# A change to a kernel

A Trainium2 kernel in Tile. Each change is traced through the code before it is run; then its result is given, and at the end why.

## The inputs

From the reference program:

~~~python
D_MODEL = 1024
BATCH = 1
SEQ = 256
DEPTH = 1
GRID_W = 64
NA_HEADS = 8
NA_HEAD_DIM = 64
NA_WIN_ROWS_MAX = 8
NA_WIN_COLS = 16
NA_WIDTH = NA_HEADS * NA_HEAD_DIM
MLA_HEADS = 8
MLA_Q_RANK = 256
MLA_KV_RANK = 128
MLA_NOPE_DIM = 64
MLA_ROPE_DIM = 32
MLA_V_DIM = 64
MLA_QK_DIM = MLA_NOPE_DIM + MLA_ROPE_DIM
MLA_WIDTH = MLA_HEADS * MLA_V_DIM
ROPE_THETA = 10000.0
ATTN_BLOCK = 128
IN_SPLITS = (NA_WIDTH, NA_WIDTH, NA_WIDTH, MLA_Q_RANK, MLA_KV_RANK, MLA_ROPE_DIM, D_MODEL, D_MODEL)
IN_COLS = 3 * NA_WIDTH + MLA_Q_RANK + MLA_KV_RANK + MLA_ROPE_DIM + 2 * D_MODEL
N_EXPERTS = 64
TOP_K = 8
N_GROUPS = 8
TOPK_GROUPS = 4
EXPERT_FF = 256
SHARED_FF = 256
ROUTED_SCALE = 2.5
MOE_CHUNK = 128
EPS = 1e-6
NEG_BIG = -1e30
DEPTH_2 = 2
CTX_LEN = 256
CHUNK = 128
A_HEADS = 4
A_HEAD_DIM = 128
A_W = A_HEADS * A_HEAD_DIM
B_GROUPS = 4
B_GROUP_DIM = 128
B_W = B_GROUPS * B_GROUP_DIM
AB_IN = 3 * A_W + 2 * B_W
AB_OUT = A_W + B_W
C_HEADS = 16
C_KV_HEADS = 4
C_HEAD_DIM = 64
def setup_inputs(seed=0):
    out = dict(first_inputs(seed))
    for name, value in second_inputs(seed + 1).items():
        if name != "x":
            out[name + "_2"] = value
    return out
def setup_inputs(seed=0):
    import zlib
    import numpy as np
    out = dict(_drawn_inputs(seed))
    spreads = {}
    factors = {'g_norm1': 8.0,
     'g_na_q': 8.0,
     'g_na_k': 8.0,
     'na_rpb': 8.0,
     'g_q_lat': 8.0,
     'w_uq': 3.748,
     'g_kv_lat': 8.0,
     'g_mla_q': 8.0,
     'g_mla_k': 8.0,
     'ctx_2': 4.189,
     'norm_g_2': 7.477,
     'ada_b_2': 3.0,
     'v_norm_g_2': 8.0,
     'spatial_b_2': 8.0,
     'sink_logit_2': 8.0,
     'final_g_2': 2.884}
    for name, (base, spread) in spreads.items():
        noise = np.random.default_rng([zlib.crc32(name.encode()), seed]).standard_normal(out[name].shape)
        drawn = base * np.exp(spread * noise) if base else spread * noise
        out[name] = __import__('jax').numpy.asarray(drawn.astype(out[name].dtype))
    for name, factor in factors.items():
        out[name] = (out[name] * factor).astype(out[name].dtype)
    return out
~~~

## The kernel

This version passes the check below. Parts that the changes do not touch are left out, as marked.

~~~python
import math
from contextlib import ExitStack
import numpy as np
import concourse.bass as bass
import concourse.tile as tile
from concourse import mybir
from concourse._compat import with_exitstack
F = mybir.dt.float32
R = mybir.dt.float32r
I32 = mybir.dt.int32
BF = mybir.dt.bfloat16
AF = mybir.ActivationFunctionType
OP = mybir.AluOpType
AX = mybir.AxisListType.X
PSUM = bass.MemoryType.PSUM
# ... lines 16 to 21 left out
C_ID, C_TRI, C_ONE, C_IOTA, C_INVF, C_REV, C_COL, C_END = 0, 128, 256, 384, 640, 656, 720, 722
@with_exitstack
def kernel_body(ctx: ExitStack, tc: tile.TileContext, A, out, dbg=None):
    nc = tc.nc
    V, S, G, T = nc.vector, nc.scalar, nc.gpsimd, nc.tensor
    ctx.enter_context(tc.manual_schedule())
    def dump(name, ap):
        if dbg is not None and name in dbg:
            nc.sync.dma_start(dbg[name], ap)
    const = ctx.enter_context(tc.tile_pool(name="const", bufs=1))
    small = ctx.enter_context(tc.tile_pool(name="small", bufs=2))
    ring = ctx.enter_context(tc.tile_pool(name="ring", bufs=8))
    hlp = [ctx.enter_context(tc.tile_pool(name=f"hlp{i}", bufs=1)) for i in range(3)]
    psum = ctx.enter_context(tc.tile_pool(name="psum", bufs=6, space=PSUM))
    psbg = ctx.enter_context(tc.tile_pool(name="psbg", bufs=2, space=PSUM))
    dram = ctx.enter_context(tc.tile_pool(name="dram", bufs=1, space=bass.MemoryType.DRAM))
    def bank(shape, name="ps", pool=None):
        n = 1
        for s in shape[1:]:
            n *= s
        t = (pool or psum).tile([128, 512], F, name=name, tag="ps")
        v = t[:shape[0], :n]
        if len(shape) == 3:
            v = v.rearrange("p (a b) -> p a b", b=shape[2])
        elif len(shape) == 4:
            v = v.rearrange("p (a b c) -> p a b c", b=shape[2], c=shape[3])
        return v
    def mm(o, l, r, start, stop):
        T.matmul(o, l, r, start=start, stop=stop)
    def mm3(o, l, r, start, stop):
        mm(o, l[0], r[0], start, False)
        mm(o, l[0], r[1], False, False)
        mm(o, l[1], r[0], False, stop)
    def kp(w2):
        return w2.rearrange("(k p) n -> p k n", p=128)
# ... lines 57 to 59 left out
    def raw_tile():
        turns_.append(turns_.pop(0))
        return turns_[-1]() if turns_[-1] else ring.tile([128, 2048], F, name="w", tag="w")
    line = [0, 1, 2]
    def hl_tile():
        line.append(line.pop(0))
        return hlp[line[-1]].tile([128, 2, 1024], R, name="hl", tag="hl")
    def load(view, dims):
        t = raw_tile()
        n = 1
        for d in dims:
            n *= d
        v = t[:, :n]
        if len(dims) == 2:
            v = v.rearrange("p (k n) -> p k n", n=dims[1])
        nc.sync.dma_start(v, view)
        return v
# ... lines 77 to 80 left out
        V.tensor_scalar(x, ss, mean, EPS, op0=OP.mult, op1=OP.add)
        V.tensor_scalar(o.bitcast(I32), x.bitcast(I32), -0.5, 1597463007.0, op0=OP.mult, op1=OP.add)
        V.tensor_scalar(h, x, -0.5, None, op0=OP.mult)
        for _ in range(3):
# ... lines 85 to 87 left out
    def rsqrt1(ss, mean, first=None):
# ... lines 89 to 96 left out
        for _ in range(3):
# ... lines 98 to 102 left out
    def split(hi, lo, src, eng=None):
        S.copy(hi, src)
        (eng or V).tensor_tensor(lo, src, hi.bitcast(F), OP.subtract)
    def hl_unit(raw, pool=None):
        k, n = raw.shape[1], raw.shape[2]
        t = (pool.tile([128, 2, 1024], R, name="hl", tag="hl") if pool else hl_tile())[:, :, :k * n].rearrange("p h (k n) -> p h k n", n=n)
        lo_turn[0] += 1
        split(t[:, 0], t[:, 1], raw, G if pool_share[0] and lo_turn[0] % pool_share[0] == 0 else V)
        return t[:, 0], t[:, 1]
# ... lines 112 to 114 left out
    class Dense:
        def __init__(self, bufs=3, ahead=2):
            self.bufs, self.ahead, self.live = bufs, ahead, 0
            self.todo, self.ready = [], []
        def nat(self, act, w3, c0, w, evac, plan=None):
            nk = w3.shape[1]
            plan = plan or PLAIN[:nk // 2]
            job = {}
            def prep(q):
                u, s = q // 2, q % 2
                if s == 0:
                    job["raw"] = load(w3[:, 4 * u:4 * u + 4, c0:c0 + w], (4, w))
                job[q] = hl_unit(job["raw"][:, 2 * s:2 * s + 2])
            def run(parts):
                if "ps" not in job:
                    job["ps"] = [bank([128, 512], "ps_d") for _ in range(2)]
                done = []
                for q, t in parts:
                    hl = job[q]
                    for k in range(2):
                        kk = 2 * q + k
                        mm3(job["ps"][t][:, :w], [a[:, kk, 128 * t:128 * t + 128] for a in act],
                            (hl[0][:, k], hl[1][:, k]), kk == 0, kk == nk - 1)
                    if q == nk // 2 - 1:
                        done.append(t)
                    if (q, t) == max((x for st in plan for x in st if x[0] == q), key=lambda x: order_of[x]):
                        self.live -= 1
                        del job[q]
                for t in done:
                    evac(t, c0, w, job["ps"][t][:, :w])
            order_of = {x: i for i, x in enumerate(x for st in plan for x in st)}
            seen = set()
            for parts in plan:
                new = [q for q, _ in parts if q not in seen]
                seen.update(new)
                q = new[0] if new else None
                self.todo.append((q is not None and (lambda q=q: prep(q)), lambda parts=parts: run(parts)))
        def tr(self, act, w3, c0, evac):
            job = {}
            def prep(cb):
                if cb == 0:
                    job["raw"] = load(w3[:, :, c0:c0 + 256], (8, 256))
                job[cb] = hl_unit(job["raw"][:, :, 128 * cb:128 * cb + 128])
            def run(cb):
                if cb == 0:
                    job["ps"] = bank([128, 2, 256], "ps_dt")
                hl = job.pop(cb)
                self.live -= 1
                for k in range(8):
                    mm3(job["ps"][:, cb], (hl[0][:, k], hl[1][:, k]), (act[0][:, k], act[1][:, k]), k == 0, k == 7)
                if cb == 1:
                    evac(c0, job["ps"])
            for cb in range(2):
                self.todo.append((lambda cb=cb: prep(cb), lambda cb=cb: run(cb)))
        def fill(self, n):
            while self.todo and len(self.ready) < n:
                prep, run = self.todo[0]
                if prep:
                    if self.live == self.bufs:
                        return
                    prep()
                    self.live += 1
                self.todo.pop(0)
                self.ready.append(run)
        def step(self, n=1):
            for _ in range(n):
                self.fill(self.ahead)
                if not self.ready:
                    return
                run = self.ready.pop(0)
                self.fill(self.ahead)
                run()
        def flush(self):
            while self.todo or self.ready:
                self.step()
    def rms_r(x, junk):
        ss = small.tile([128, 2], F, name="ss_row")
        for t in range(2):
            S.activation(junk, x[:, t], AF.Square, accum_out=ss[:, t:t + 1])
        r = small.tile([128, 2], F, name="r_row")
        rsqrt(r, ss, 2, 1.0 / 1024)
        return r
    def norm_rows(x, xn, junk=None):
# ... lines 198 to 221 stand in the diff
        V.tensor_scalar(xn, x, rsqrt1(ss, 1.0 / 1024), None, op0=OP.mult)
    def turn_tile(xn, t, a, b, hl, tmp, qs=(0, 1), pk=False):
        for q in qs:
            ps = bank([128, 4, 128], "ps_t")
            f = tmp().rearrange("p (a b) -> p a b", b=128)
            for kk in range(4):
                k = 4 * q + kk
                T.transpose(ps[:, kk], xn[:, k::8] if pk else xn[:, 128 * k:128 * k + 128], ident)
            for kk in range(4):
                k = 4 * q + kk
                S.activation(f[:, kk], ps[:, kk], AF.Identity, scale=a[:, k:k + 1], bias=b[:, k:k + 1])
            hi, lo = [x[:, 4 * q:4 * q + 4, 128 * t:128 * t + 128] for x in hl]
            V.tensor_copy(hi, f)
            V.tensor_sub(lo, f, hi.bitcast(F))
    def hl_tiles(pool, k, name):
        return [pool.tile([128, k, 256], R, name=name + "h"), pool.tile([128, k, 256], R, name=name + "l")]
    def spread(d):
        ps = bank([128, 512], "ps_ex")
        mm(ps, cst[:, C_ONE:C_ONE + 128], d, True, True)
        return ps
    hab = ctx.enter_context(tc.tile_pool(name="hab", bufs=1, side="right"))
    def hab_tile():
        return hab.tile([128, 2, 2048], R, name="hab", tag="hab")
    moe = ExitStack()
    mw1 = moe.enter_context(tc.tile_pool(name="mw1", bufs=1, side="right"))
# ... lines 247 to 269 stand in the diff
            nc.gpsimd.dma_start(gvec[24 + i:25 + i, 64 * h:64 * h + 64], A[n])
    rows(nc.gpsimd, gvec, 26, A["g_q_lat"].rearrange("o (k p) -> (o k) p", p=128))
    for i, n in enumerate(("g_kv_lat", "g_mla_q", "g_mla_k")):
        rows(nc.gpsimd, gvec, 28 + i, A[n])
    g_n2 = fw.tile([128, 8], F, name="g_n2")
# ... lines 275 to 286 stand in the diff
    def small_vectors():
        ps = bank([128, 64], "ps_vec")
        T.transpose(ps, gvec, ident[:64, :64])
        V.tensor_copy(gv, ps)
        V.scalar_tensor_tensor(gv[:, 24:25], gv[:, 24:25], 64 ** -0.5, gv[:, 25:26], op0=OP.mult, op1=OP.mult)
        V.scalar_tensor_tensor(gv[:, 29:30], gv[:, 29:30], 96 ** -0.5, gv[:, 30:31], op0=OP.mult, op1=OP.mult)
    g_l = [gv[:, 8:16], gv[:, 16:24]]
    w_ada, ada2 = A["w_ada"][0], A["ada_w_2"]
    cols, rowd = {}, {}
    def gate_rows(n, cond, t):
        nc.gpsimd.dma_start(t, rowd[n, cond].rearrange("a b -> (a b)").rearrange("(o d) -> o d", o=1).to_broadcast([128, 1024]))
    parts_1 = ("shift1", "scale1", "gate1", "shift2", "scale2", "gate2")
    def ada_group(names, which, sums=None):
        ps = bank([128, 512], "ps_ada", psbg)
        one = len(names) == 1
        nk = 1 if sums is not None else 4 if one else 8
# ... lines 303 to 309 left out
        for g in range(4):
            i, c = (idx[g // 2], 256 * (g % 2)) if one else (idx[g], 0)
            mm(ps[32 * g:32 * g + 32, :nb], ident[0:24, i:i + 1].to_broadcast([24, 32]), b_ada[:, c:c + nb], True, False)
        for k in range(nk):
            if which == 0:
                c0 = 1024 * parts_1.index(names[0])
                w = sums if sums is not None else load(w_ada[128 * k:128 * k + 128, c0:c0 + 2048], (2048,))
            elif one:
                w = load(ada2[0, 256 * k:256 * k + 256, 2048:3072].rearrange("(k p) n -> p k n", p=128), (2, 1024))
                w = w.rearrange("p k n -> p (k n)")
            else:
                l = int(names[0][-1])
                w = load(ada2[l, 128 * k:128 * k + 128, 0:2048], (2048,))
            for j in range(2 if one else 1):
                for g in range(4):
                    s = cT[:, which, 2 * k + j if one else k] if sums is None else cst[:, C_ONE:C_ONE + 32]
# ... lines 326 to 329 left out
        m = fw.tile([128, 512], F, name="m_ada")
        V.tensor_copy(m[:, :nb], ps[:, :nb])
        for v, n in enumerate(names):
            if n == "gate1":
                V.tensor_scalar(m[64 * v:64 * v + 64], m[64 * v:64 * v + 64], 0.5, None, op0=OP.mult)
            if n.startswith("gate"):
# ... lines 336 to 339 left out
                cols[n] = None
# ... lines 341 to 343 left out
        pt = bank([128, 4, 128], "ps_col", psum)
        for c in range(4):
            T.transpose(pt[:, c], m[:, 128 * c:128 * c + 128], ident)
        for v, n in enumerate(names):
            if n.startswith("gate"):
                continue
            t = const.tile([128, 2, 8], F, name=n)
            conds = range(1 + which)
            for cond in conds:
                src = pt.rearrange("p c (q g z) -> p q g z c", q=2, g=2)[:, v, :, cond]
                V.tensor_copy(t[:, cond].rearrange("p (h c) -> p h c", c=4), src)
            if n in ("shift2", "scale2"):
                pt2 = bank([128, 8], "ps_col", psum)
                for k in range(8):
                    for g in range(2):
                        r = 64 * v + 32 * g
# ... lines 360 to 366 stand in the diff
        yield
    class Ada:
# ... lines 369 to 375 stand in the diff
        def step(self, n=1):
            for _ in range(n):
                while self.q:
                    try:
                        next(self.q[0])
                        self.done += 1
                        break
                    except StopIteration:
                        self.q.pop(0)
        def until(self, name):
            while name not in cols:
                self.step()
        def last(self, n):
            self.step(sum(9 if len(x) == 2 else 4 for x, _ in self.names) - self.done - n)
    def weighed(a, w, s, first, by):
        o = a if first else w
        if by is S:
            S.activation(o, w, AF.Copy, scale=s)
# ... lines 394 to 397 left out
    def by_pool(a):
        for k in range(8):
            w = load(w_ada[128 * k:128 * k + 128, 4096:6144], (2048,))
            for h in range(2):
                c = slice(1024 * h, 1024 * h + 1024)
                weighed(a[:, c], w[:, c], cT[:, 0, k, 0:1], k == 0, S)
                yield
        yield from ada_group(("scale2", "gate2"), 0, a)
    def gate_later(pool, gate):
        a = pool.tile([128, 1024], F, name="gsum")
        nc.scalar.dma_start(a, A["ada_b_2"][1:2, 2048:3072].to_broadcast([128, 1024]))
        for _ in range(4):
            yield
        S.activation(a, a, AF.Copy, scale=1.0 / 128)
        for k in range(8):
            if k % 2 == 0:
                w = load(ada2[1, 128 * k:128 * k + 256, 2048:3072].rearrange("(k p) n -> p k n", p=128), (2, 1024))
            weighed(a, w[:, k % 2], cond2[:, k:k + 1], False, G)
            for _ in range(2):
                yield
        for h in range(2):
            S.copy(gate[:, 512 * h:512 * h + 512], spread(a[:, 512 * h:512 * h + 512]))
            yield
    ada = Ada()
    beat = [0]
    def tick():
        i = beat[0]
        beat[0] += 1
        ada.step(int(BY_T[i]))
        for _ in range(int(BY_G[i])):
            next(lane, None)
    w_c = kp(A["w_in_c_2"][0])
# ... lines 430 to 444 left out
    def mixer(D, hook, pool, wk, hT, head):
        w_ab = kp(A["w_in_ab_2"][0])
# ... lines 447 to 451 left out
        def ev_v(t, c0, w, ps):
            S.activation(v[:, t], ps, AF.Identity, accum_out=st_v[:, 0, t:t + 1])
        def ev_xb(t, c0, w, ps):
            S.copy(xb[:, t], ps)
# ... lines 456 to 467 left out
        D.nat(hT, w_ab, 1536, 512, ev_xb)
        for c0 in (2048, 2304):
            D.tr(hT, w_ab, c0, ev_gb)
        for c0 in (1024, 1280):
            D.tr(hT, w_ab, c0, ev_ga)
        for c0 in (0, 256):
            D.tr(hT, w_ab, c0, ev_u)
        def step(n):
            for _ in range(n):
                D.step()
                hook["beat"]()
# ... lines 479 to 484 left out
        w_o = kp(A["w_out_ab_2"][0])
        D.nat(yT, w_o, 0, 512, residual(wk, X, gb))
        D.nat(yT, w_o, 512, 512, residual(wk, X, gb, V), TRAIL)
# ... lines 488 to 508 left out
        def four_a(g):
# ... lines 510 to 513 left out
            S.copy(af[g], ps)
# ... lines 515 to 544 left out
        step(4)
        return D, late_pool
    def residual(wk, x, gate, eng=None, then=None):
        def f(t, c0, w, ps):
            tmp = wk.tile([128, 512], F, name="tmp")
            V.tensor_tensor(tmp, ps, gate[:, c0:c0 + w], OP.mult)
            (eng or G).tensor_tensor(x[:, t, c0:c0 + w], x[:, t, c0:c0 + w], tmp, OP.add)
            if then:
                then(t)
        return f
    f1 = ExitStack()
    hT = hab_tile().rearrange("p h (k n) -> p h k n", n=256)
# ... lines 557 to 577 stand in the diff
        def nat(self, act, w3, c0, w, evac):
            nk, job = w3.shape[1], {}
            def run(u, hl):
                if u == 0:
                    job["ps"] = [bank([128, 512], "ps_b", psbg) for _ in range(2)]
                for t in range(2):
                    for k in range(2):
                        mm3(job["ps"][t][:, :w], [a[:, 2 * u + k, 128 * t:128 * t + 128] for a in act],
                            (hl[0][:, k], hl[1][:, k]), u == 0 and k == 0, 2 * u + k == nk - 1)
                if 2 * u + 2 == nk:
                    for t in range(2):
                        evac(t, c0, w, job["ps"][t][:, :w])
            for u in range(nk // 2):
                self.add(w3[:, 4 * (u // 2):4 * (u // 2) + 4, c0:c0 + w], (4, w), slice(2 * (u % 2), 2 * (u % 2) + 2),
                         lambda hl, u=u: run(u, hl))
        def tr(self, act, w3, c0, evac):
            job = {}
            def run(u, hl):
                if u == 0:
                    job["ps"] = [bank([128, 256], "ps_bt", psbg) for _ in range(2)]
                for c in range(2):
                    for k in range(4):
                        mm3(job["ps"][c], [x[:, k, 128 * c:128 * c + 128] for x in hl], [a[:, 4 * u + k] for a in act],
                            u == 0 and k == 0, u == 1 and k == 3)
                if u == 1:
                    for c in range(2):
                        evac(c0 // 128 + c, job["ps"][c])
            for u in range(2):
                self.add(w3[:, :, c0:c0 + 256], (8, 256), slice(4 * u, 4 * u + 4), lambda hl, u=u: run(u, hl))
        def add(self, view, dims, rows, run):
            self.items.append((len(self.dense), 2.6))
            self.dense.append([view, dims, rows, run])
        def call(self, f, cost=1.0):
            self.items.append((f, cost))
        def left(self, keep):
            return sum(c for _, c in self.items[:-keep])
        def split(self, n, pool=None):
            while self.cut < min(n, len(self.dense)):
                view, dims, rows, run = self.dense[self.cut]
                if self.cut % 2 == 0:
                    self.raw = load(view, dims)
                self.dense[self.cut] = (hl_unit(self.raw[:, rows], pool), run)
                self.cut += 1
        def step(self, n=1):
            for _ in range(n):
                if not self.items:
                    return
                i = self.items.pop(0)[0]
                if callable(i):
                    i()
                    continue
                self.split(i + 1 + i % 2)
                hl, run = self.dense[i]
                self.dense[i] = None
                run(hl)
                self.split(i + 2 + i % 2)
# ... lines 634 to 636 left out
    def twice(x):
        x = x.rearrange("p (h x) -> p h x", x=64)
        return x.unsqueeze(2).to_broadcast([128, x.shape[1], 2, 64])
    def shared_items(B, ps):
        sa_ = vcat[:, 0:2]
        raw = []
        def act():
            S.activation(sa_, ps[0], AF.Silu)
            V.tensor_tensor(sa_, sa_, ps[1], OP.mult)
            raw.append(load(kp(A["w_sh_down"][0]), (2, 1024)))
        def dn(n, t):
            p = bank([128, 512], "ps_b", psbg)
            for j in range(2):
                mm(p, sa_[:, j, 128 * t:128 * t + 128], raw[0][:, j, 512 * n:512 * n + 512], j == 0, j == 1)
            c = slice(512 * n, 512 * n + 512)
            ys = mw.tile([128, 512], F, name="ys", bufs=1)
            V.tensor_tensor(ys, p, g2[:, c], OP.mult)
            V.tensor_add(X[:, t, c], X[:, t, c], ys)
# ... lines 655 to 658 left out
    def context_stream(B, rooms):
        w_ab, w_o = kp(A["w_in_ab_2"][0]), kp(A["w_out_ab_2"][0])
# ... lines 661 to 664 left out
        st = {}
        class Pool:
            def tile(self, *a, **k):
                return rooms[0].tile(*a, **k)
# ... lines 669 to 675 left out
        def norm(l):
# ... lines 677 to 680 left out
            def turn(k2):
# ... lines 682 to 707 left out
        def four(i):
            fc = st["fc"]
            if i > 0:
                pf = bank([128, 256], "ps_f2", psbg)
                spectrum(pf, fc, st["af"])
                mirrored(y[:, 3 + i], pf, st["g"][:, i - 1])
            if i < 4:
                ps = bank([128, 256], "ps_f", psbg)
# ... lines 716 to 718 left out
                S.copy(st["af"], ps)
        B.call(four_in)
        B.nat(h, w_ab, 1536, 512, ev_xb)
        for c0 in (2048, 2304):
# ... lines 723 to 725 left out
        def ev_v(t, c0, w, ps):
            if t == 0:
                st["sum"] = small.tile([128, 2, 2], F, name="sum_v")
            S.activation(half("v")[:, t], ps, AF.Identity, accum_out=st["sum"][:, 0, t:t + 1])
# ... lines 730 to 747 left out
        def space():
            for h2 in range(2):
                ps = bank([128, 2, 256], "ps_sv", psbg)
# ... lines 751 to 762 left out
        B.nat(h, w_ab, 512, 512, ev_v)
        B.call(ln)
        for c0 in (1024, 1280):
            B.tr(h, w_ab, c0, ev_g)
        B.call(space, 2.0)
        for c0 in (0, 256):
# ... lines 769 to 782 left out
        B.nat(h, w_o, 0, 512, ev_o)
        B.nat(h, w_o, 512, 512, ev_o)
        norm(1)
        def ev_kc(t, c0, w, ps):
            V.tensor_copy(kc[:, t], ps[:, 0:256])
            S.copy(vcat[:, t], ps[:, 256:512])
        B.nat(h, w_c, 1024, 512, ev_kc)
    def xt_tile(pool, n=2048):
        return pool.tile([128, n], F, name="xt", bufs=1)
    sa = ExitStack()
    pa = sa.enter_context(tc.tile_pool(name="pa", bufs=1))
# ... lines 794 to 799 left out
    with ExitStack() as s1:
        p1 = s1.enter_context(tc.tile_pool(name="p1", bufs=1))
        wk = s1.enter_context(tc.tile_pool(name="wk_a", bufs=2))
        qk = xt_tile(mw1).rearrange("p (i t n) -> p i t n", i=2, t=2)
        qn, kn = qk[:, 0], qk[:, 1]
        ssq = p1.tile([128, 2, 2, 8], F, name="ssq")
        lat = p1.tile([128, 2, 416], F, name="lat")
        ssl = p1.tile([128, 2, 2], F, name="ssl")
        def ev_lat(t, c0, w, ps):
            V.tensor_copy(lat[:, t], ps)
            sq = wk.tile([128, 512], F, name="sq")
            S.activation(sq[:, :256], ps[:, :256], AF.Square, accum_out=ssl[:, 0, t:t + 1])
            S.activation(sq[:, 256:384], ps[:, 256:384], AF.Square, accum_out=ssl[:, 1, t:t + 1])
        def ev_qk(t, c0, w, ps):
            i = c0 // 512
            S.copy((qn, kn)[i][:, t], ps)
            sq = wk.tile([128, 512], F, name="sq")
            S.activation(sq, ps, AF.Square)
# ... lines 818 to 823 stand in the diff
        nc.gpsimd.dma_start(posi, A["positions"].rearrange("o (t p) -> p (o t)", p=128))
        posf = pp.tile([128, 2], F, name="posf")
        V.tensor_copy(posf, posi)
        ang = pp.tile([128, 2, 16], F, name="ang")
        for t in range(2):
            V.tensor_scalar(ang[:, t], cst[:, C_INVF:C_INVF + 16], posf[:, t:t + 1], None, op0=OP.mult)
        two_pi = 2.0 * math.pi
        parts = []
        rest = two_pi
        for i in range(4):
            e = 2.0 ** (5 + 8 * i)
            c = math.floor(rest * e) / e if i < 3 else float(np.float32(rest))
            parts.append(c)
# ... lines 837 to 860 left out
            less(2, part, 1.0)
        G.tensor_scalar(ang, ang, 3.1415925, -3.1415925, op0=OP.min, op1=OP.max)
        G.tensor_scalar(tmp, ang, -1.0, None, op0=OP.mult)
        def finish_tab():
            V.tensor_tensor(tmp, tmp, ang, OP.max)
            V.tensor_scalar(tmp, tmp, -1.0, math.pi / 2, op0=OP.mult, op1=OP.add)
            for h in range(2):
# ... lines 868 to 879 stand in the diff
        rsqrt(rl[:, 1], ssl[:, 1], 2, 1.0 / 128)
        for t in range(2):
            V.tensor_scalar(lat[:, t, 0:256], lat[:, t, 0:256], rl[:, 0, t:t + 1], None, op0=OP.mult)
            V.tensor_scalar(lat[:, t, 256:384], lat[:, t, 256:384], rl[:, 1, t:t + 1], None, op0=OP.mult)
        D.step(1)
        tick()
        D.step(1)
        latT = p1.tile([128, 3, 256], F, name="latT")
        for c in range(3):
            if c != 1:
                ps = bank([128, 2, 256], "ps_t")
            for t in range(2):
                T.transpose(ps[:, c % 2, 128 * t:128 * t + 128], lat[:, t, 128 * c:128 * c + 128], ident)
            S.activation(latT[:, c], ps[:, c % 2], AF.Copy, scale=gv[:, 26 + c:27 + c])
        wq = load(A["w_uq"][0].rearrange("(c p) n -> p c n", p=128), (2, 768))
        wkv = load(A["w_ukv"][0], (1024,))
        D.step(1)
        tick()
# ... lines 898 to 910 left out
        def up(t):
            rope_m(krt[:, t].unsqueeze(1), lat[:, t, 384:416].unsqueeze(1), t, 1, "rk")
            G.tensor_copy(km[:, t, :, 64:96], krt[:, t].unsqueeze(1).to_broadcast([128, 8, 32]))
            for n in range(2):
                ps = bank([128, 4, 128], "ps_kv")
                mm(ps, latT[:, 2, 128 * t:128 * t + 128], wkv[:, 512 * n:512 * n + 512], True, True)
                S.copy(km[:, t, 4 * n:4 * n + 4, 0:64], ps[:, :, 0:64])
                V.tensor_copy(vm[:, t, 4 * n:4 * n + 4], ps[:, :, 64:128])
            for n in range(2):
# ... lines 920 to 922 left out
                S.copy(qm[:, t, 4 * n:4 * n + 4, 0:64], ps[:, :, 0:64])
                rope_m(qm[:, t, 4 * n:4 * n + 4, 64:96], ps[:, :, 64:96], t, 4, "rq4")
        def sums(t):
            for i, src in enumerate((km, qm)):
# ... lines 927 to 934 left out
        tick()
        D.step(1)
        up(1)
        sums(0)
        D.step(1)
        tick()
# ... lines 941 to 943 left out
        for i, src in enumerate((qn, kn)):
# ... lines 945 to 947 left out
        sums(1)
        D.step(1)
        tick()
        rm = p1.tile([128, 2, 2, 8], F, name="rm")
        rsqrt(rm.rearrange("p a b c -> p (a b c)"), ssm.rearrange("p a b c -> p (a b c)"), 32, 1.0 / 96)
        for i, (src, dst) in enumerate(((qn, qT), (kn, kT))):
            for c2 in range(2):
                ps = bank([128, 2, 256], "ps_t")
                for cc in range(2):
                    for t in range(2):
                        c = 2 * c2 + cc
                        T.transpose(ps[:, cc, 128 * t:128 * t + 128], src[:, t, 128 * c:128 * c + 128], ident)
                if i == 0:
                    S.activation(dst[:, 2 * c2:2 * c2 + 2], ps, AF.Copy, scale=gv[:, 24:25])
                else:
                    S.copy(dst[:, 2 * c2:2 * c2 + 2], ps)
        for i, src in enumerate((qm, km)):
            for t in range(2):
                (G if i == 1 else V).tensor_tensor(src[:, t], src[:, t], rm[:, i, t].unsqueeze(2).to_broadcast([128, 8, 96]), OP.mult)
        for _ in range(3):
            D.step()
            tick()
        for i, (src, dst) in enumerate(((qm, qmT), (km, kmT))):
            for h2 in range(4):
                ps = bank([96, 2, 256], "ps_t")
                for hh in range(2):
                    for t in range(2):
                        T.transpose(ps[:, hh, 128 * t:128 * t + 128], src[:, t, 2 * h2 + hh], ident)
                if i == 0:
                    S.activation(dst[:, 2 * h2:2 * h2 + 2], ps, AF.Copy, scale=gv[0:96, 29:30])
                else:
                    V.tensor_copy(dst[:, 2 * h2:2 * h2 + 2], ps)
    mp = moe.enter_context(tc.tile_pool(name="mp", bufs=1, side="right"))
    acc = mp.tile([128, 2, 1024], F, name="acc", tag="acc")
    pys = ExitStack()
    py = pys.enter_context(tc.tile_pool(name="py", bufs=1, side="right"))
    yT = {n: hl_tiles(py, 4, "y_" + n) for n in ("na", "mla")}
    lane = by_pool(acc.rearrange("p t n -> p (t n)"))
    wk = sa.enter_context(tc.tile_pool(name="wk_c", bufs=2))
# ... lines 987 to 991 left out
    def at_a(n):
        kind, u, j, t = units[n]
        ps = bank([128, 2, 256], "ps_s")
# ... lines 995 to 1007 left out
        V.tensor_reduce(nm, s, AX, OP.max, negate=True)
        sm = small.tile([128, 2], F, name="sm", bufs=3)
        for i in range(2):
            S.activation(p[:, i], s[:, i], AF.Exp, bias=nm[:, i:i + 1], accum_out=sm[:, i:i + 1])
# ... lines 1012 to 1017 left out
    def at_c(n):
        kind, u, j, t = units[n]
        p, _ = ust.pop(n)
        ps = bank([128, 2, 2, 128], "ps_pt")
        for i in range(2):
            for kt in range(2):
                T.transpose(ps[:, i, kt], p[:, i, 128 * kt:128 * kt + 128], ident)
        if t == 0 and j == 0:
            pt = hl_tile().bitcast(F).rearrange("p j (i k n) -> p j i k n", i=2, k=2)
            pts.update({j: pt[:, j] for j in range(2)})
        S.copy(pts[j][:, :, :, 128 * t:128 * t + 128], ps)
    def at_d(n):
        kind, u, _, _ = units[n]
        ps = bank([128, 2, 256], "ps_y")
# ... lines 1032 to 1038 left out
    D = Dense()
    def queue(n, i, kind):
        box = []
        def ev_gate(t, c0, w, ps):
            if t == 0:
                box.append(p2.tile([128, 2, 512], F, name="th", bufs=2))
            S.activation(box[0][:, t], ps, AF.Tanh, scale=0.5)
        def ev_pr(t, c0, w, ps):
            m, th = mg[:, t, c0:c0 + w], box[0]
            if i == 0:
                V.scalar_tensor_tensor(m, th[:, t], 1.0, ps, op0=OP.add, op1=OP.mult)
# ... lines 1050 to 1056 stand in the diff
            queue(n, i, kind)
    bias_load(0)
    for n in range(19):
        if n < 16:
            at_a(n)
        if n == 4:
            bias_load(1)
        if 1 <= n < 17:
            at_b(n - 1)
        tick()
        if n == 16:
            D.fill(2)
# ... lines 1069 to 1072 left out
    sa.close()
    dump("yna", yT["na"][0].bitcast(F))
    dump("ymla", yT["mla"][0].bitcast(F))
    with ExitStack() as st:
        p2 = st.enter_context(tc.tile_pool(name="p2", bufs=1))
        wk = st.enter_context(tc.tile_pool(name="wk_d", bufs=2))
        mg = p2.tile([128, 2, 1024], F, name="mg")
        g1 = p2.tile([128, 1024], F, name="g1")
        mT = hl_tiles(p2, 8, "mT")
        def merge_t(k2):
            ps = bank([128, 2, 256], "ps_t")
            for kk in range(2):
                k = 2 * k2 + kk
# ... lines 1086 to 1098 stand in the diff
        w_out = kp(A["w_out"][0])
        ss = [small.tile([128, 2], F, name=f"ss_x{t}") for t in range(2)]
        def square(t, h):
            c = slice(512 * h, 512 * h + 512)
            S.activation(acc[:, t, c], X[:, t, c], AF.Square, accum_out=ss[t][:, h:h + 1])
            if h == 0:
                V.tensor_scalar(ss[t][:, 0:1], ss[t][:, 0:1], EPS * 1024, None, op0=OP.add)
        def scaled(t):
            V.tensor_scalar(acc[:, t], X[:, t], rsqrt1(ss[t][:, 1:2], 1.0 / 1024, ss[t][:, 0:1]), None, op0=OP.mult)
# ... lines 1108 to 1111 left out
        D.nat(mT, w_out, 0, 512, residual(wk, X, g1))
        D.nat(mT, w_out, 512, 512, residual(wk, X, g1, V, last), TRAIL)
        pool_share[0] = 0
        D.fill(2)
# ... lines 1116 to 1118 left out
        S.activation(warm, ident[0:1, 0:1], AF.Sigmoid)
        for _ in range(3):
            D.step()
            tick()
        for _ in lane:
            pass
        for _ in range(2):
            D.step()
            tick()
        for t in range(2):
            square(t, 0)
        while D.todo or D.ready:
            D.step()
            tick()
    f1.close()
    dump("x1", X)
    mp2 = moe.enter_context(tc.tile_pool(name="mp2", bufs=1, side="right"))
    prst = ExitStack()
    pre = prst.enter_context(tc.tile_pool(name="pre", bufs=1, side="right"))
# ... lines 1138 to 1145 left out
    G.tensor_copy(identb, ident)
# ... lines 1147 to 1155 left out
    def pieces(members):
        r, off = [], 0
        for j, (_, _, w) in enumerate(members):
# ... lines 1159 to 1162 left out
    def choose(sets, x=""):
# ... lines 1164 to 1167 left out
        for q, members in enumerate(sets):
# ... lines 1169 to 1184 left out
            r.append({"members": members, "pieces": pieces(members)})
# ... lines 1186 to 1190 left out
    def gather(c, between=None):
        r, sl, slb, sets, x, xt = c
        nq = len(sets)
        for k2 in range(4):
            ps = bank([128, 2, 256], "ps_g")
            for kk in range(2):
                k = 2 * k2 + kk
                for t in range(2):
                    for h in range(2):
                        mm(ps[:, kk, :128 * nq], xg[:, h, t, k], sl[:, t, :nq].rearrange("p q s -> p (q s)"),
                           t == 0 and h == 0, t == 1 and h == 1)
            for kk in range(2):
                k = 2 * k2 + kk
                src = ps[:, kk, :128 * nq]
# ... lines 1205 to 1235 left out
        ps, a = g["gu"][:, h], g["a"]
# ... lines 1237 to 1244 left out
        ps = bank([128, 2, 128], "ps_at")
# ... lines 1246 to 1251 left out
        ps = bank([128, 512], "ps_dn")
# ... lines 1253 to 1271 left out
    def load_gu(ids, h, at=None):
# ... lines 1273 to 1288 left out
            t = hlp[len(r)].tile([128, 2, 1024], R, name="hl", tag="hl").bitcast(F) if spare else \
# ... lines 1290 to 1317 left out
    with ExitStack() as st:
# ... lines 1319 to 1329 left out
        def turned(t, q, by):
# ... lines 1331 to 1333 left out
            def evac():
# ... lines 1335 to 1398 left out
        c0 = choice(0)
# ... lines 1400 to 1455 left out
        V.scalar_tensor_tensor(posm, pos, 1.0, ms, op0=OP.add, op1=OP.mult)
# ... lines 1457 to 1465 left out
        fixed[1].append(load_gu(range(2, 4), 1, pre.tile([128, 2, 2048], F, name="wp")))
# ... lines 1467 to 1485 left out
    turns_.insert(0, lambda: hlp[2].tile([128, 2, 1024], R, name="hl", tag="hl").bitcast(F).rearrange("p a b -> p (a b)"))
# ... lines 1487 to 1500 left out
    for n, members in enumerate(groups):
# ... lines 1502 to 1507 left out
        if n == len(fixed):
            prst.close()
            rooms.append(bgst.enter_context(tc.tile_pool(name="bgb", bufs=1)))
# ... lines 1511 to 1546 left out
    bg.split(len(bg.dense), late.enter_context(tc.tile_pool(name="bgc", bufs=1)))
    xst = ExitStack()
    xp.append(xst.enter_context(tc.tile_pool(name="xp", bufs=1)))
    with tc.If(number(order[0:1, 2, 0:1], engs, 256) > 32):
# ... lines 1551 to 1556 left out
        def pair(e0):
# ... lines 1558 to 1579 left out
    D, hook, hT = Dense(), {}, []
# ... lines 1581 to 1600 left out
    with ExitStack() as st:
# ... lines 1602 to 1604 left out
        with ExitStack() as s2:
            mx = s2.enter_context(tc.tile_pool(name="mx", bufs=1, side="right"))
            def head(xn):
                def turned(t, q):
                    turn_tile(xn[t], t, cols["scale_0"][:, 0], cols["shift_0"][:, 0], hT,
                              lambda: wk.tile([128, 512], F, name="tmp"), (q,))
# ... lines 1611 to 1623 left out
                return s2.enter_context(tc.tile_pool(name="mx2", bufs=1, side="right"))
# ... lines 1625 to 1654 left out
            def ev_kv(t, c0, w, ps):
                if t == 0:
                    kd.append(ring.tile([128, 2048], F, name="w", tag="w").rearrange("p (t h u x) -> p t h u x", t=4, h=4, u=2))
# ... lines 1658 to 1670 left out
            xn = [mx2.tile([128, 1024], F, name=f"xn{t}") for t in range(2)]
# ... lines 1672 to 1680 left out
                turn_tile(xn[t], t, cols["scale_1"][:, 0], cols["shift_1"][:, 0], hT,
                          lambda: wk.tile([128, 512], F, name="tmp"), (q,))
# ... lines 1683 to 1701 left out
        lp = lpst.enter_context(tc.tile_pool(name="lp", bufs=1, side="right"))
        qS = hab_tile().rearrange("p h (k n) -> p (h k) n", n=256)
        kk = [lp.tile([128, 4, 512], R, name="kk" + n) for n in "hl"]
# ... lines 1705 to 1715 left out
        def keys(i, u):
# ... lines 1717 to 1721 left out
            hi, lo = [x[:, 2 * i:2 * i + 2, 256 * u:256 * u + 256] for x in kk]
# ... lines 1723 to 1725 left out
        def w_a(n):
            c, t = wunits[n]
            nm = small.tile([128, 2], F, name="nm", bufs=3)
            pss = []
# ... lines 1730 to 1767 left out
        def w_d(c):
            ps = bank([128, 256], "ps_o")
            pt = wpt.pop(c)
# ... lines 1771 to 1862 left out
def _layouts(inputs):
    rpb = np.asarray(inputs["na_rpb"])[0]
    pr, pc = np.arange(128) // 64, np.arange(128) % 64
# ... lines 1866 to 1868 left out
    st = np.clip(pc - 8, 0, 48)
# ... lines 1870 to 1879 left out
def kernel(**inputs):
# ... lines 1881 to 1884 left out
    A = {n: nc.dram_tensor("in_" + n, a.shape, mybir.dt.from_np(a.dtype), kind="ExternalInput").ap()
# ... lines 1886 to 1891 left out
~~~

## The check

Each version is built for the chip and then run in the instruction-level simulator with its race detector on. The run must end, and the outputs must be finite and agree with the reference within bounds. A version can fail by a data race, a semaphore race, a deadlock, NaN or inf, wrong values, a read of memory that it has not written, or a refusal by the build. The simulator fills memory that was never written with NaN and refuses most reads of bytes that still belong to an earlier tile. Tile gives a tile its slot at its first write; tiles of one tag take their slots in the order in which the code first writes them, while other ready work may be reordered; a deadlock over slots is found when the kernel is built.

## Change 1, to the kernel above

~~~diff
--- before.py
+++ after.py
@@ -198,24 +198,6 @@
         r = rms_r(x, xn[:, 0] if junk is None else junk)
         for t in range(2):
             V.tensor_scalar(xn[:, t], x[:, t], r[:, t:t + 1], None, op0=OP.mult)
-    def transpose_rows(xn):
-        r = []
-        for k2 in range(4):
-            ps = bank([128, 2, 256], "ps_t")
-            for kk in range(2):
-                k = 2 * k2 + kk
-                for t in range(2):
-                    T.transpose(ps[:, kk, 128 * t:128 * t + 128], xn[:, t, 128 * k:128 * k + 128], ident)
-            r.append(ps)
-        return r
-    def affine_hl(pss, a, b, hl, pool, k2):
-        f = pool.tile([128, 2, 256], F, name="hfull", bufs=2)
-        for kk in range(2):
-            k = 2 * k2 + kk
-            S.activation(f[:, kk], pss[k2][:, kk], AF.Identity, scale=a[:, k:k + 1], bias=b[:, k:k + 1])
-        hi, lo = hl[0][:, 2 * k2:2 * k2 + 2], hl[1][:, 2 * k2:2 * k2 + 2]
-        V.tensor_copy(hi, f)
-        V.tensor_sub(lo, f, hi.bitcast(F))
     def norm_tile(x, xn):
         ss = small.tile([128, 1], F, name="ss_t", bufs=3)
         S.activation(xn, x, AF.Square, accum_out=ss)
@@ -247,23 +229,26 @@
     frontst = ExitStack()
     fw = frontst.enter_context(tc.tile_pool(name="fw", bufs=1))
     cst = const.tile([128, C_END], F, name="cst")
-    nc.sync.dma_start(cst, A["cst"])
     ident = cst[:, C_ID:C_ID + 128]
     iota = cst[:, C_IOTA:C_IOTA + 256]
     def rows(q, t, r, ap):
         q.dma_start(t[r:r + ap.shape[0], 0:ap.shape[1]], ap)
     vec = fw.tile([64, 128], F, name="vec")
     gvec = fw.tile([64, 128], F, name="gvec")
+    X = const.tile([128, 2, 1024], F, name="X")
     V.memset(gvec, 0.0)
-    for i, n in enumerate(("c", "c_2", "c_ctx_2")):
-        ap = A[n] if len(A[n].shape) == 2 else A[n].rearrange("(o d) -> o d", o=1)
-        rows(nc.sync, vec, 8 * i, ap.rearrange("o (k p) -> (o k) p", p=128))
-    rows(nc.sync, vec, 24, A["g_norm1"].rearrange("o (k p) -> (o k) p", p=128))
+    rows(nc.sync, vec, 0, A["c"].rearrange("o (k p) -> (o k) p", p=128))
+    nc.sync.dma_start(cst[:, :C_TRI], A["cst"][:, :C_TRI])
+    for t in range(2):
+        nc.sync.dma_start(X[:, t], A["x"][0, 128 * t:128 * t + 128])
+    rows(nc.scalar, vec, 24, A["g_norm1"].rearrange("o (k p) -> (o k) p", p=128))
+    rows(nc.scalar, vec, 32, A["b_ada"][:, 0:2048].rearrange("o (k p) -> (o k) p", p=128))
+    rows(nc.scalar, vec, 8, A["c_2"].rearrange("o (k p) -> (o k) p", p=128))
+    rows(nc.scalar, vec, 16, A["c_ctx_2"].rearrange("(o k p) -> (o k) p", p=128, o=1))
+    nc.scalar.dma_start(cst[:, C_TRI:], A["cst"][:, C_TRI:])
     b_ada = fw.tile([24, 512], F, name="b_ada")
     nc.scalar.dma_start(b_ada[0:12], A["b_ada"][0].rearrange("(a b) -> a b", b=512))
     nc.scalar.dma_start(b_ada[12:24], A["ada_b_2"].rearrange("l (a b) -> (l a) b", b=512))
-    X = const.tile([128, 2, 1024], F, name="X")
-    nc.scalar.dma_start(X, A["x"][0].rearrange("(t p) d -> p t d", p=128))
     rows(nc.gpsimd, gvec, 8, A["norm_g_2"].rearrange("l (k p) -> (l k) p", p=128))
     for i, n in enumerate(("g_na_q", "g_na_k")):
         for h in range(2):
@@ -275,12 +260,17 @@
     nc.gpsimd.dma_start(g_n2, A["g_norm2"].rearrange("o (p k) -> p (o k)", p=128))
     cT = fw.tile([128, 2, 8, 32], F, name="cT")
     V.memset(cT, 0.0)
-    ps = bank([128, 32], "ps_vec")
-    T.transpose(ps, vec[:32], ident[:32, :32])
-    g_n1 = fw.tile([128, 8], F, name="g_n1")
-    S.copy(g_n1, ps[:, 24:32])
+    pair = fw.tile([128, 2], F, name="pair")
+    V.tensor_tensor(pair, ident[:, 0:65:64], ident[:, 32:97:64], OP.add)
+    ps = bank([128, 48], "ps_vec")
+    T.transpose(ps, vec[:48], ident[:48, :48])
     for i in range(3):
         S.activation(cT[:, min(i, 1), :, i // 2], ps[:, 8 * i:8 * i + 8], AF.Silu)
+    g_n1 = fw.tile([128, 8], F, name="g_n1")
+    V.tensor_copy(g_n1, ps[:, 24:32])
+    b_n1 = fw.tile([128, 16], F, name="b_n1")
+    V.tensor_copy(b_n1, ps[:, 32:48])
+    V.tensor_scalar(b_n1[:, 8:16], b_n1[:, 8:16], 1.0, None, op0=OP.add)
     cond2 = const.tile([128, 8], F, name="cond2")
     G.tensor_copy(cond2, cT[:, 1, :, 0])
     gv = fw.tile([128, 64], F, name="gv")
@@ -360,7 +350,7 @@
                         mm(pt2[64 * g:64 * g + 64, k:k + 1], m[:, k::8], ident[:, r:r + 1], True, True)
                 V.tensor_copy(t[:, 0], pt2)
             if n.startswith("scale"):
-                g = {"scale1": g_n1, "scale2": g_n2, "scale_0": g_l[0], "scale_1": g_l[1]}[n]
+                g = {"scale2": g_n2, "scale_0": g_l[0], "scale_1": g_l[1]}[n]
                 for cond in conds:
                     V.scalar_tensor_tensor(t[:, cond], t[:, cond], 1.0, g, op0=OP.add, op1=OP.mult)
             cols[n] = t
@@ -369,7 +359,7 @@
         def __init__(self):
             self.q = []
             self.done = 0
-            self.names = ((("shift1", "scale1"), 0), (("gate1", "shift2"), 0),
+            self.names = ((("gate1", "shift2"), 0),
                           (("shift_0", "scale_0"), 1), (("gate_0",), 1), (("shift_1", "scale_1"), 1))
             for names, which in self.names:
                 self.q.append(ada_group(names, which))
@@ -557,21 +547,102 @@
     hT = [hT[:, i] for i in range(2)]
     D = Dense()
     w_in = kp(A["w_in"][0])
-    with ExitStack() as st:
+    def opening(evac, xn):
+        st = ExitStack()
         n0 = st.enter_context(tc.tile_pool(name="n0c", bufs=1))
-        xn = n0.tile([128, 2, 1024], F, name="xn")
+        w1 = kp(w_ada)
+        mod1 = fw.tile([128, 2, 8], F, name="mod1")
+        blocks = ((1536, 416), (0, 512), (512, 512))
+        raw, hl, sums, wa = {}, {}, {}, {}
+        def ada_in(c):
+            wa[c] = [load(w1[:, :, 1024 * v + 256 * c:1024 * v + 256 * c + 256], (8, 256)) for v in range(2)]
+        def block_in(b, u):
+            c0, w = blocks[b]
+            raw[b, u] = load(w_in[:, 4 * u:4 * u + 4, c0:c0 + w], (4, w))
+        def prep(b, q):
+            hl[b, q] = hl_unit(raw[b, q // 2][:, 2 * (q % 2):2 * (q % 2) + 2])
+        def modulation(c):
+            ps = bank([128, 512], "ps_ada", psbg)
+            w = wa.pop(c)
+            for k in range(8):
+                for v in range(2):
+                    o = 64 * v + 32 * (k % 2)
+                    mm(ps[o:o + 32, 0:256], cT[:, 0, k], w[v][:, k], k < 2, k > 5)
+            m = n0.tile([128, 256], F, name="m1", bufs=2)
+            V.tensor_copy(m, ps[:, 0:256])
+            pt = bank([128, 2, 256], "ps_t", psbg)
+            for kk in range(2):
+                for t in range(2):
+                    T.transpose(pt[:, kk, 128 * t:128 * t + 128], xn[:, t, 128 * (2 * c + kk):128 * (2 * c + kk) + 128], ident)
+            def cols_():
+                pc = ps[:, 256:260].rearrange("p (k v) -> p k v", v=2)
+                for kk in range(2):
+                    mm(pc[:, kk], m[:, 128 * kk:128 * kk + 128], pair, True, True)
+                k = slice(2 * c, 2 * c + 2)
+                V.tensor_tensor(mod1[:, 0, k], pc[:, :, 0], b_n1[:, k], OP.add)
+                V.tensor_tensor(mod1[:, 1, k], pc[:, :, 1], b_n1[:, 8 + 2 * c:10 + 2 * c], OP.add)
+                V.tensor_tensor(mod1[:, 1, k], mod1[:, 1, k], g_n1[:, k], OP.mult)
+                f = n0.tile([128, 2, 256], F, name="hfull", bufs=2)
+                for kk in range(2):
+                    k = 2 * c + kk
+                    S.activation(f[:, kk], pt[:, kk], AF.Identity, scale=mod1[:, 1, k:k + 1], bias=mod1[:, 0, k:k + 1])
+                hi, lo = [x[:, 2 * c:2 * c + 2] for x in hT]
+                V.tensor_copy(hi, f)
+                V.tensor_sub(lo, f, hi.bitcast(F))
+            return cols_
+        def dense(b, q):
+            c0, w = blocks[b]
+            if q == 0:
+                sums[b] = [bank([128, 512], "ps_d") for _ in range(2)]
+            h = hl.pop((b, q))
+            for t in range(2):
+                for k in range(2):
+                    mm3(sums[b][t][:, :w], [a[:, 2 * q + k, 128 * t:128 * t + 128] for a in hT],
+                        (h[0][:, k], h[1][:, k]), q == 0 and k == 0, q == 3 and k == 1)
+            if q == 3:
+                for t in range(2):
+                    evac[b](t, c0, w, sums[b][t][:, :w])
+        ada_in(0)
+        block_in(0, 0)
+        block_in(1, 0)
+        ada_in(1)
+        block_in(2, 0)
         for t in range(2):
             norm_tile(X[:, t], xn[:, t])
-        ada.step(6)
-        pss = transpose_rows(xn)
-        D.nat(hT, w_in, 1536, 416, lambda *a: f1_hook["lat"](*a))
-        f1_hook = {}
-        ada.until("scale1")
-        for k2 in range(4):
-            affine_hl(pss, cols["scale1"][:, 0], cols["shift1"][:, 0], hT, n0, k2)
-            if k2 < 2:
-                D.fill(k2 + 1)
+        ready = modulation(0)
+        ada_in(2)
+        prep(0, 0)
+        ready()
+        prep(1, 0)
+        dense(0, 0)
+        prep(2, 0)
+        dense(1, 0)
+        ready = modulation(1)
+        ada_in(3)
+        prep(0, 1)
+        ready()
+        dense(2, 0)
+        prep(1, 1)
+        dense(0, 1)
+        prep(2, 1)
+        ready = modulation(2)
+        dense(1, 1)
+        ready()
+        block_in(0, 1)
+        block_in(1, 1)
+        block_in(2, 1)
         small_vectors()
+        prep(0, 2)
+        dense(2, 1)
+        prep(1, 2)
+        ready = modulation(3)
+        dense(0, 2)
+        ready()
+        for i in range(1, 6):
+            if i < 5:
+                prep((i + 1) % 3, 2 + (i + 1) // 3)
+            dense(i % 3, 2 + i // 3)
+        st.close()
     class Stream:
         def __init__(self):
             self.items, self.dense, self.cut = [], [], 0
@@ -818,6 +889,7 @@
             V.tensor_reduce(ssq[:, i, t], sq.rearrange("p (h d) -> p h d", d=64), AX, OP.add)
         def ev_vn(t, c0, w, ps):
             V.tensor_copy(vn[:, t], ps)
+        opening((ev_lat, ev_qk, ev_qk), qk.rearrange("p i t n -> p (i t n)").rearrange("p (t d) -> p t d", t=2))
         tab = p1.tile([128, 2, 2, 2, 16], F, name="tab")
         pp = s1.enter_context(tc.tile_pool(name="pp", bufs=1))
         posi = pp.tile([128, 2], I32, name="posi")
@@ -868,12 +940,16 @@
                 S.activation(tab[:, :, 0, h], tmp, AF.Sin)
             S.activation(tab[:, :, 1, 1], ang, AF.Sin)
             V.tensor_scalar(tab[:, :, 1, 0], tab[:, :, 1, 1], -1.0, None, op0=OP.mult)
-        f1_hook["lat"] = ev_lat
-        D.nat(hT, w_in, 0, 512, ev_qk)
-        D.nat(hT, w_in, 512, 512, ev_qk)
+        th = raw_tile().rearrange("p (i t n) -> p i t n", i=2, t=2)
+        def ev_early(i):
+            def f(t, c0, w, ps):
+                S.activation(th[:, i, t], ps, AF.Tanh, scale=0.5)
+            return f
         D.nat(hT, w_in, 1024, 512, ev_vn)
+        for i in range(2):
+            D.nat(hT, w_in, 1952 + 1024 * i, 512, ev_early(i))
+        D.fill(2)
         for _ in range(4):
-            D.step()
             tick()
         rl = p1.tile([128, 2, 2], F, name="rl")
         rsqrt(rl[:, 0], ssl[:, 0], 2, 1.0 / 256)
@@ -1050,7 +1126,10 @@
             else:
                 V.scalar_tensor_tensor(th[:, t], th[:, t], 1.0, ps, op0=OP.add, op1=OP.mult)
                 V.tensor_tensor(m, m, th[:, t], OP.add)
-        D.nat(hT, w_in, 1952 + 1024 * i + 512 * n, 512, ev_gate)
+        if n == 0:
+            box.append(th[:, i])
+        else:
+            D.nat(hT, w_in, 1952 + 1024 * i + 512 * n, 512, ev_gate)
         D.nat(yT[kind], kp(A["w_proj_" + kind][0]), 512 * n, 512, ev_pr)
     for n in range(2):
         for i, kind in enumerate(("na", "mla")):
@@ -1086,13 +1165,14 @@
                 for t in range(2):
                     T.transpose(ps[:, kk, 128 * t:128 * t + 128], mg[:, t, 128 * k:128 * k + 128], ident)
             split(mT[0][:, 2 * k2:2 * k2 + 2], mT[1][:, 2 * k2:2 * k2 + 2], ps)
-        for s in range(24):
+        for s in range(16):
             D.step()
-            tick()
-            if s == 8:
+            for _ in range(1 + s % 2):
+                tick()
+            if s == 3:
                 ada.until("gate1")
                 gate_rows("gate1", 0, g1)
-            if s == 13:
+            if s == 5:
                 merge_t(0)
                 merge_t(1)
         pys.close()
~~~

### Trace

1. Hunks in order.
- `transpose_rows` and `affine_hl` are removed.
- The input loads are re-split between the sync and scalar queues. `cst` arrives in two pieces, `X` moves up, and `vec` grows to 48 used rows.
- New `pair`, `b_n1` and `mod1` in `fw`; the transpose of `vec` now covers 48 rows.
- `scale1` leaves the ada dictionary and its group leaves `Ada.names`.
- `opening` replaces the first block. It touches ring tag `w`, the `hl` pools, `psbg` banks, six `ps_d` banks, `hT`, and a small pool `n0c`.
- `opening` is called with `qk` memory as `xn`.
- `th` takes one ring slot; two early gate jobs join the first `D`.
- `queue` uses `th` for n == 0, and the merge loop goes from 24 trips to 16.

2. Do the `vec` rows match their consumers? Rows 0-7 are `c`, 8-15 `c_2`, 16-23 the context vector, 24-31 `g_norm1`, 32-47 `b_ada[:, 0:2048]`. The transpose output is [128, 48]. Columns 24:32 become `g_n1` and 32:48 become `b_n1`, whose upper half gets 1.0 added. All 48 rows are written before `T.transpose(ps, vec[:48], ident[:48, :48])`. `ident` needs columns 0:128 of `cst`, which is what the first piece `cst[:, :C_TRI]` brings. The context vector is taken as 1-D; its shape is not printed, and the old code allowed that case.

3. Is the modulation arithmetic right? For k = 0..7 and v = 0, 1 the output is at `o = 64 * v + 32 * (k % 2)`, so there are four quadrants, each started once (`k < 2`) and stopped at k = 6 or 7. The Trainium skill's PSUM page says a starting matmul clears bits per bank and quadrant, so the four open groups do not clear one another. `pair` column 0 has ones at rows 0 and 32, column 1 at rows 64 and 96, so it adds even and odd k. `pc` reuses columns 256:260 of the same bank after `m` has been copied; its two single matmuls use disjoint columns and accumulate nothing further. `mod1[:, 1]` becomes (w + b + 1) * g, the old formula. Each vector operation has at most one PSUM input. The values hold.

4. Does `pair` collide with the later `def pair(e0)`? Both bind a local of `kernel_body`, but `cols_` runs inside `opening`, long before the later `def`. The tile is what it reads.

5. Does `ev_qk` overwrite `xn` too early? `xn` is a view of `qk`. Its last reads are the transposes in `modulation(3)`, and the first `ev_qk` comes from `dense(1, 3)`, later in program order and on the same tile, so the dependency is tracked.

6. Are the `hT` columns ready when `dense` reads them? `dense(b, q)` reads 2q and 2q+1, written by the `ready()` of chunk q. Trip q = 0: `ready()` precedes `dense(0, 0)`. Middle: the second `ready()` precedes `dense(0, 1)`. Last: the fourth precedes the loop that runs q = 3. The final loop with i = 1..5 gives `dense` (1,2), (2,2), (0,3), (1,3), (2,3), and preps (2,2), (0,3), (1,3), (2,3), each before its use.

7. Do the ring and `hl` slots suffice? Loads before `modulation(0)`: 2 + 1 + 1 + 2 + 1 = 7 of 8. `ada_in(2)` asks for two, making 9, and can reuse the two released by `modulation(0)`, already issued. `ada_in(3)` follows `modulation(1)` likewise. The three `hlp` pools hold (0,0), (1,0), then (2,0); (0,1) takes the slot freed by `dense(0, 0)`. At most three are needed. The definition of `turns_` is left out.

8. Do the `psbg` banks suffice? Each `modulation` takes `ps` and `pt`, two slots, and the matching `ready()` comes before the next `modulation`. That is two of two, with release between.

9. Do the `psum` banks suffice? `psum` has `bufs=6`, and `bank` gives every tile the tag `ps` with `t = (pool or psum).tile(...)`. In `dense`, `sums[b] = [bank([128, 512], "ps_d") for _ in range(2)]` at q == 0:
- `dense(0, 0)`: 2 slots live
- `dense(1, 0)`: 4
- `dense(2, 0)`: 6, the whole pool.

The 48-column `ps_vec` bank is readable and released before this. The six sums are released only after the evacuation at q == 3, the first being `dense(0, 3)` at i = 3 of the last loop.

Between these stands `small_vectors()`, after `block_in(2, 1)`. Its first line is `ps = bank([128, 64], "ps_vec")` with no pool argument, so it asks `psum` for a seventh slot, at `T.transpose(ps, gvec, ident[:64, :64])`. That write must wait until `sums[0][0]` or another sum is released.

10. Can that release happen? It needs the matmuls of `dense(0, 2)` and `dense(0, 3)`, both after the transpose in TensorE program order, and the `ev_lat` evacuation that reads their sums. The body enters `tc.manual_schedule()`, so instructions keep the written order per engine. The skill's TensorE page says only LDWEIGHTS is pulled ahead and MATMULs stay in program order. The transpose waits on matmuls queued behind it: a cycle over slots. The one escape would be a scheduler that lifts the later matmuls over the unready transpose, since none of them reads `gv`; the name and the hand-placed fill and step calls speak against that. In the old code the call came after four `ps_t` banks had been consumed and no sums were open, so it had room.

11. Remaining places. The first `D` now has 4 + 8 = 12 steps, equal to the old 16 less the four removed steps. `w_proj` has nk = 4, two steps per job under the plain plan, so the old merge loop is 2 * (4+2+4+2) = 24 and the new one is 24 - 8 = 16. Ticks: 8 * 1 + 8 * 2 = 24, unchanged. `merge_t(0)` and `merge_t(1)` at s == 5 follow the four n == 0 steps. Inside `queue`, `th` is the outer view, since `ev_pr`'s `th` is local to it; `th[:, i]` is [128, 2, 512] and is written by `ev_early` beforehand. Its columns 1952 + 1024 i agree with the old gate for n == 0. Holding one ring slot leaves seven.

12. Weighing: values, names and counts close. The open fault is the seventh `psum` bank requested by `small_vectors()` while six sums are open, whose release lies behind it on TensorE. It is met when slots are assigned, so a deadlock reported during the build is forecast. The remaining doubt is whether the order is really held there.

Verdict before the run: it deadlocks (chance of passing: 25 in 100).

### Result

The version deadlocked.

~~~text
DeadlockException: Deadlock detected!
Tile ps_vec_407 (needed by I-408, InstMatmult from kernel.py::279) is waiting for a slot of tag 'ps' of pool 'psum' (bufs=6); all of that tag's slots are held by ps_d_251, ps_d_252, ps_d_268, ps_d_269, ps_d_323, ps_d_324.
Tile w_721 (needed by I-722, InstDMACopy from kernel.py::75) is waiting for a slot of tag 'w' (without tag= or offset=, a tile's tag is its name) of pool 'ring' (bufs=8); all of that tag's slots are held by w_306, w_308, w_401, w_403, w_405, w_621, w_634, w_675.
If the tiles on a line above must be live at the same time, raise bufs= for their tag or give some of them another tag.
  line 1968, in kernel: with tile.TileContext(nc) as tc:
~~~

## Trying a fix

Steps 9 and 10 found this fault. `ps_vec_407`, the transpose in `small_vectors()`, waits on the six `ps_d` tiles of `dense`. The second line, `w_721`, likely follows from the stalled TensorE queue. A repair must give this tile a slot outside `psum`; `psbg` is free between `modulation(2)` and `modulation(3)`.

~~~diff
--- before.py
+++ after.py
@@ -276,5 +276,5 @@
     gv = fw.tile([128, 64], F, name="gv")
     def small_vectors():
-        ps = bank([128, 64], "ps_vec")
+        ps = bank([128, 64], "ps_vec", psbg)
         T.transpose(ps, gvec, ident[:64, :64])
         V.tensor_copy(gv, ps)
~~~

At the call, the second `ready()` before it has consumed both `psbg` tiles of `modulation(2)`, so one of two slots serves `ps_vec`, and `V.tensor_copy(gv, ps)` frees it before `modulation(3)` asks for two. The six sums then fill `psum` without a seventh claimant, and the ring slots should drain. The risk is a second shortage in `ring`, where `th` now stays live through left-out code. Chance of passing: 79 in 100.

The patched version passed the check.

The run confirms that one slot of `psbg` for `ps_vec` is enough, and that the `ring` line followed from the same stop, since `th` and every `ring` request are unchanged; the patched version was not run on a chip. The patch cures the fault for the check. One tile of `modulation(3)` now waits for the copy into `gv`. "A repair must give this tile a slot outside `psum`" is false: the call could also follow `st.close()`. "The second `ready()` before it" is the third, and the nearest.

## Why change 1 failed

The rule, that a tile waits for a free slot of its tag and pool, comes from the message; under `tc.manual_schedule()` a release that needs work written later on the waiting instruction's own engine, here the matmuls of `dense(0, 2)` and `dense(0, 3)` on TensorE, cannot end that wait. In the earlier kernel the call came before any `D` step, with no `ps_d` open. Nothing in `opening` reads `gv`: it uses `g_n1` and `b_n1`, so neither the place of the call nor its pool matters to the values there.

On a chip. The build stops while the instructions are being ordered, so no program exists and nothing reaches a chip.

The trace in hindsight. The forecast before the first run was right. Steps 9 and 10 decided it and hold. Step 10 left open whether a scheduler would lift "the later matmuls over the unready transpose"; the result settles that it did not. Step 7 counted `ring` slots without the definition of `turns_`, which is left out, and step 11's step counts rested on `PLAIN`, whose definition is not printed. Step 2's context-vector shape was a guess from the old code. The message's `ring` line was not forecast.

To carry over. When a change holds several accumulation banks open across interleaved blocks, count, at each request for a tile of that pool and tag before the first evacuation, the tiles still live there, and include the requests inside a helper called in between. A request beyond `bufs` is a deadlock when every slot's release needs work that must come after the request.
